# A change to a kernel

A Trainium2 kernel in raw Bass. Each change is traced through the code before it is run; then its result is given, and at the end why.

## The inputs

From the reference program:

~~~python
D_MODEL = 1024
BATCH = 1
SEQ = 1024
DEPTH = 1
CHUNK = 64
Q_BLOCK = 128
SGU_CHUNK = 128
HEAD_DIM = 64
D_ATTN = D_MODEL // 2
N_ATTN_HEADS = D_ATTN // HEAD_DIM
D_SGU = D_MODEL // 2
SGU_GROUP_DIM = 64
N_SGU_GROUPS = D_SGU // SGU_GROUP_DIM
D_MIX = D_ATTN + D_SGU
D_IN = 3 * D_ATTN + N_ATTN_HEADS + 2 * D_SGU
D_FF = -(-8 * D_MODEL // (3 * 256)) * 256
EPS = 1e-6
CTX_LEN = 256
GRID_W = 64
N_HEADS = 16
N_KV_HEADS = 4
GROUP = N_HEADS // N_KV_HEADS
HEAD_DIM_2 = D_MODEL // N_HEADS
ATTN_WIDTH = N_HEADS * HEAD_DIM_2
KV_WIDTH = N_KV_HEADS * HEAD_DIM_2
WINDOW = 128
ROPE_BASE = 10000.0
CONV_WIDTH = D_MODEL
CONV_SIZE = 3
N_EXPERTS = 16
EXPERT_FF = D_MODEL
CAPACITY_FACTOR = 2
N_MOD = 6
IN_WIDTH = ATTN_WIDTH + 2 * KV_WIDTH + 3 * CONV_WIDTH + 2 * D_MODEL
NEG_INF = -1e30
_drawn_inputs = setup_inputs
def setup_inputs(seed=0):
    out = dict(first_inputs(seed))
    for name, value in second_inputs(seed + 1).items():
        if name != "x":
            out[name + "_2"] = value
    return out
def setup_inputs(seed=0):
    import zlib
    import numpy as np
    out = dict(_drawn_inputs(seed))
    spreads = {}
    factors = {'sgu_ln_g': 4.874,
     'sgu_ln_b': 8.0,
     'ctx_2': 20.699,
     'b_mod_2': 3.038,
     'norm1_g_2': 7.39,
     'attn_sink_2': 8.0,
     'norm2_g_2': 51.621,
     'final_norm_g_2': 7.518,
     'c_ctx_2': 5.181,
     'w_proj_attn_2': 3.121}
    for name, (base, spread) in spreads.items():
        noise = np.random.default_rng([zlib.crc32(name.encode()), seed]).standard_normal(out[name].shape)
        drawn = base * np.exp(spread * noise) if base else spread * noise
        out[name] = jnp.asarray(drawn.astype(out[name].dtype))
    for name, factor in factors.items():
        out[name] = (out[name] * factor).astype(out[name].dtype)
    return out
~~~

## The kernel

This version passes the check below. Parts that the changes do not touch are left out, as marked.

~~~python
from contextlib import ExitStack
import numpy as np
import concourse.bass as bass
from concourse import mybir
F32 = mybir.dt.float32
F32R = mybir.dt.float32r
U32 = mybir.dt.uint32
ALU = mybir.AluOpType
ACT = mybir.ActivationFunctionType
AX = mybir.AxisListType
KB = 256
EPS = 1e-6
# ... lines 13 to 45 left out
SEM_OF = {event: sem for sem, events in SHARED.items() for event in events.split()}
# ... lines 47 to 61 left out
class Engine:
    def __init__(self, name, e, marks):
        self.name, self.e, self.marks, self.seen = name, e, marks, {}
        self.turn, self.freed, self.kept = 0, [None] * 8, ()
# ... lines 66 to 85 left out
    def bank(self, *freed_by):
        while self.turn % 8 in self.kept:
# ... lines 88 to 160 left out
):
    ctx = ExitStack()
    with ctx:
# ... lines 164 to 270 left out
        def w_split(n):
# ... lines 272 to 274 left out
            return tuple(s[:, o:o + nk * cols_].rearrange("p (k n) -> p k n", n=cols_) for o in (0, lo))
# ... lines 276 to 315 left out
        bank_of = {}
        def feat_group(pe, n, mt, h, rhs, sem, key, freed_by, ready=None):
            H, L = w_split(n)
            b = pe.bank(*freed_by)
            bank_of[(sem, *key)] = b
# ... lines 321 to 338 left out
        def ps(sem, *key):
            return PS[:, bank_of.get((sem, *key), 0), :]
        def turn4(pe, src, k0, m, sem, key, freed_by):
            b = pe.bank(*freed_by)
            bank_of[(sem, *key)] = b
# ... lines 344 to 596 left out
        def turn1(pe, s, c):
# ... lines 598 to 602 left out
            bank_of["p1_turned", s, c] = b
# ... lines 604 to 622 left out
        def turn_o1(pe, g):
# ... lines 624 to 626 left out
            bank_of["o1_turned", g] = b
# ... lines 628 to 631 left out
        def between1(pe, s, u0):
            p = s // 8
            for u in (4 * (s % 8) + u0, 4 * (s % 8) + u0 + 1):
# ... lines 635 to 643 left out
                if k == 0:
                    pe.take(6, *q1_out(g))
                    bank_of["q1_acc", g] = 6
# ... lines 647 to 766 left out
        def at_scaler(i):
            return "ACT DVE POOL".split()[i % 3]
# ... lines 769 to 781 left out
        def zu_scaler(i):
            return "ACT DVE".split()[i % 2]
# ... lines 784 to 788 left out
        def z_part(pe, s, i, kg):
            n = W_Z + 2 * s + kg
            H, L = w_split(n)
            if kg == 0:
                bank_of["z_acc", s, i] = pe.bank("z_out", s, i)
# ... lines 794 to 798 left out
        def z_pe(pe):
# ... lines 800 to 803 left out
            bank_of["o1_turned", 7] = b
# ... lines 805 to 813 left out
            for i0 in (0, 4):
# ... lines 815 to 817 left out
                if i0 == 0:
                    pe.wait_ge("ws_masked")
                    for g0 in (0, 4):
                        ev = ("ws_out_v", g0) if g0 else ("ws_out_a", g0)
                        b = pe.bank(*ev)
                        bank_of["ws_turned", g0] = b
# ... lines 824 to 911 left out
        def merge_pe(pe):
# ... lines 913 to 916 left out
            for g in range(8):
                b = pe.bank("sg_out", g)
                bank_of["sg_acc", g] = b
# ... lines 920 to 923 left out
            pe.kept = range(6)
# ... lines 925 to 927 left out
            pe.kept = ()
# ... lines 929 to 934 left out
        def merge_act(act):
# ... lines 936 to 947 left out
            for c in range(2):
                w_high(act, W_O + c + 2)
                if c:
                    for P in "P1 P2 P6 P7".split():
# ... lines 952 to 961 left out
        def merge_dve(dve):
# ... lines 963 to 981 left out
            for c in range(2):
                w_low(dve, W_O + c + 2)
                if c:
                    for P in "P1 P2 P6 P7".split():
                        gu_low(dve, 0, P)
# ... lines 987 to 1034 left out
        def mod_load(sp, q):
# ... lines 1036 to 1039 left out
            else:
                sp.wait_ge("xn2_turned", "T4", 3)
# ... lines 1042 to 1071 left out
        def mod_sum_pe(pe, n):
            b = pe.bank("mod_row", *MOD_PAIRS[n][1])
            pe.wait_ge("masks", "one")
            for a, (c, j) in enumerate(MOD_PAIRS[n]):
                bank_of["mod_sum", c, j] = b
# ... lines 1077 to 1089 left out
        GU_ORDER = "P1 P6 P2 P7 P5 P4 P3".split()
        GU_B = {"P1": "B11", "P2": "B21", "P3": "B22", "P4": "T4", "P5": "T1", "P6": "T2", "P7": "T3"}
        XN = {T: (rr(kb, 4, 512), rr(kb + 8, 4, 512)) for T, kb in (
            ("B11", 32), ("B21", 48), ("B22", 0), ("T1", 16), ("T2", 64), ("T3", 80), ("T4", 128))}
# ... lines 1094 to 1098 left out
        def xn_source(T, i):
            a, b = half512(0), half512(1)
            return {"B11": x1[:, i, a], "B21": x1[:, i, b], "B22": x1[:, i + 4, b], "T1": x1[:, i, a],
                    "T3": x1[:, i + 4, a], "T2": t2[i], "T4": x1[:, i, b]}[T]
        def xn_ready(T, i):
            if T[0] == "B":
                return "xt1_scaled", i + 4 * (T == "B22")
            return ("xt1_diff_v", i) if T == "T1" else ("xt1_diff_p", T, i)
# ... lines 1107 to 1112 left out
        def xn_diff_dve(dve, i):
            dve.wait_ge("xt1_scaled", i + 4)
            dve.wait_ge("xn2_turned", "B11", i)
            dve.tensor_tensor(x1[:, i, 0:512], x1[:, i + 4, 0:512], x1[:, i, 0:512], ALU.subtract).then_inc(*dve.did("xt1_diff_v", i))
        def xn_diff_pool(pool, T, i):
            a, b = half512(0), half512(1)
            pool.wait_ge("xt1_diff_v", i)
            if T == "T3":
                pool.tensor_tensor(x1[:, i + 4, a], x1[:, i + 4, b], x1[:, i + 4, a], ALU.subtract).then_inc(*pool.did("xt1_diff_p", T, i))
            elif T == "T2":
                pool.tensor_tensor(t2[i], x1[:, i + 4, b], x1[:, i, a], ALU.subtract).then_inc(*pool.did("xt1_diff_p", T, i))
            else:
                pool.wait_ge("xt1_diff_p", "T2", i)
                pool.wait_ge("xn2_turned", "B21", i)
                pool.tensor_tensor(x1[:, i, b], t2[i], x1[:, i, b], ALU.subtract).then_inc(*pool.did("xt1_diff_p", T, i))
        def turn_xn(pe, T, i):
            pe.wait_ge(*xn_ready(T, i))
            turn4(pe, xn_source(T, i), 0, 4, "xn2_turned", (T, i), ("xn2_low", T, i))
        def xn_high(act, T, i):
            act.wait_ge("xn2_turned", T, i)
            if T == "T4":
                act.wait_ge("xn2_turned", "T2", 3)
                act.wait_ge("xt1_scaled", 7)
                act.wait_ge("xt1_diff_p", "T4", 3)
            act.activation(XN[T][0][:, :, tile128(i)], turned("xn2_turned", T, i), ACT.Copy).then_inc(*act.did("xn2_high", T, i))
        def xn_low(dve, T, i):
            dve.wait_ge("xn2_high", T, i)
            dve.tensor_tensor(XN[T][1][:, :, tile128(i)], turned("xn2_turned", T, i),
                              XN[T][0][:, :, tile128(i)].bitcast(F32), ALU.subtract).then_inc(*dve.did("xn2_low", T, i))
        def gu_source(c, P):
            v = w_raw(W_GU + c)
            return {"P1": v[:, 0:4, 0:128], "P2": v[:, 4:8, 0:128], "P4": v[:, 4:8, 128:256], "P6": S_of["S2"],
                    "P7": S_of["S3"], "P5": S_of["S1"], "P3": S_of["S4"]}[P]
        def gu_split(c, P):
            n = (7 * c + GU_ORDER.index(P)) % 8
            kb = 16 + 16 * ((W_O + n // 4) % 2) + 4 * (n % 4)
            return tuple(piece(kb + a, 512, F32R).rearrange("p (k n) -> p k n", n=128) for a in (0, 2))
        def gu_high(act, c, P):
# ... lines 1151 to 1154 left out
            if P in ("P6", "P7", "P5", "P3"):
                act.wait_ge("gu_sum", c, {"P6": "S2", "P7": "S3", "P5": "S1", "P3": "S4"}[P])
            if m < 8:
                act.wait_ge(*w_done.get(W_O + 2 + m // 4, ("w_low", 0)))
            else:
                act.wait_ge("gu_acc", (m - 8) // 7, GU_ORDER[(m - 8) % 7])
            act.activation(gu_split(c, P)[0], gu_source(c, P), ACT.Copy).then_inc(*act.did("w_high", W_GU + c, P))
        def gu_low(dve, c, P):
            if c == 22:
                return
            H, L = gu_split(c, P)
            dve.wait_ge("w_high", W_GU + c, P)
            dve.tensor_tensor(L, gu_source(c, P), H.bitcast(F32), ALU.subtract).then_inc(*dve.did("w_low", W_GU + c, P))
            if P == "P3":
                dve.named("w_low", W_GU + c)
        def gu_sums(pool, c):
# ... lines 1171 to 1175 left out
            for S, P, a, b, op in (("S1", "P5", a21, a22, ALU.add), ("S2", "P6", S_of["S1"], a11, ALU.subtract),
                                   ("S3", "P7", a11, a21, ALU.subtract), ("S4", "P3", a12, S_of["S2"], ALU.subtract)):
# ... lines 1178 to 1184 left out
        def gu_product(pe, c, P):
            H, L = gu_split(c, P)
            Bh, Bl = XN[GU_B[P]]
            if P == "P2":
                bank_of["gu_acc", c, P] = bank_of["gu_acc", c, "P1"]
                pe.wait_ge("gu_silu", c, "s1")
            elif P == "P3":
                bank_of["gu_acc", c, P] = bank_of["gu_acc", c, "P5"]
                pe.wait_ge("gu_up", c, "C22")
            else:
                bank_of["gu_acc", c, P] = pe.bank(*{"P1": ("gu_silu", c, 0), "P6": ("gu_up", c, "U2"), "P7": ("gu_up", c, "U3"),
                                                    "P5": ("gu_up", c, "C12"), "P4": ("gu_up", c, "C21")}[P])
            pe.wait_ge("w_low", W_GU + c, P)
            pe.wait_ge("xn2_low", GU_B[P], 3)
            for k in range(4):
                t = mm3(pe, ps("gu_acc", c, P), (H[:, k, :], L[:, k, :]), (Bh[:, k, :], Bl[:, k, :]),
                        k == 0 and P not in ("P2", "P3"), k == 3, **(dict(skip_group_check=True) if P in ("P2", "P3") else {}))
            t.then_inc(*pe.did("gu_acc", c, P))
            if c == 21 and P in ("P5", "P3"):
                w_done[W_GU + 20 + (P == "P3")] = ("gu_acc", c, P)
        def gu_s1(c):
            return ar(120, 512) if c else sil[1]
        def gu_first(act, c):
            act.wait_ge("gu_acc", c, "P1")
            if c:
                act.wait_ge("gu_up", c - 1, "U2")
            act.activation(gu_s1(c), ps("gu_acc", c, "P1"), ACT.Copy).then_inc(*act.did("gu_silu", c, "s1"))
        def gu_silu0(act, c):
            act.wait_ge("gu_acc", c, "P2")
            if c:
                act.wait_ge("h_out", c - 1, 0)
            act.activation(sil[0], ps("gu_acc", c, "P2"), ACT.Silu).then_inc(*act.did("gu_silu", c, 0))
# ... lines 1217 to 1219 left out
        def gu_u2(dve, c):
            dve.wait_ge("gu_silu", c, "s1")
            dve.wait_ge("gu_acc", c, "P6")
            dve.tensor_tensor(u2, ps("gu_acc", c, "P6"), gu_s1(c), ALU.add).then_inc(*dve.did("gu_up", c, "U2"))
        def gu_u3(dve, c):
            dve.wait_ge("gu_up", c, "U2")
            dve.wait_ge("gu_acc", c, "P7")
            dve.tensor_tensor(u3, ps("gu_acc", c, "P7"), u2, ALU.add).then_inc(*dve.did("gu_up", c, "U3"))
        def gu_c22(dve, c):
            dve.wait_ge("gu_up", c, "U3")
            dve.wait_ge("gu_acc", c, "P5")
            if c >= 2:
                dve.wait_ge(f"h_st{c % 2}", c - 2)
            dve.tensor_tensor(ho[c % 2][:, 512:1024], ps("gu_acc", c, "P5"), u3, ALU.add).then_inc(*dve.did("gu_up", c, "C22"))
        def gu_c21(dve, c):
            dve.wait_ge("gu_acc", c, "P4")
            dve.tensor_tensor(ho[c % 2][:, 0:512], u3, ps("gu_acc", c, "P4"), ALU.subtract).then_inc(*dve.did("gu_up", c, "C21"))
        def gu_c12(dve, c):
            dve.wait_ge("gu_acc", c, "P3")
            if c:
                dve.wait_ge("h_out", c - 1, 1)
            dve.tensor_tensor(sil[1], ps("gu_acc", c, "P3"), u2, ALU.add).then_inc(*dve.did("gu_up", c, "C12"))
# ... lines 1242 to 1264 left out
        DN_ORDER = "P1 P2 P5 P6 P7 P4 P3".split()
        hs = [tuple(rr(32 + 4 * j + a, 512) for a in (0, 2)) for j in range(4)]
        ws = [tuple(rr(48 + 4 * j + a, 512) for a in (0, 2)) for j in range(4)]
# ... lines 1268 to 1276 left out
        H_RING = [(P, t, b) for P, b in (("P1", "A11"), ("P2", "A12"), ("P7", "A11"), ("P4", "A22")) for t in range(11)]
        W_RING = [(P, t, b) for P, b in (("P1", "B11"), ("P2", "B21"), ("P7", "B22")) for t in range(11)]
# ... lines 1279 to 1303 left out
        def w_ring_load(sp, j):
            (P, t, b), s_ = W_RING[j], ring_slot(j)
            if ring_before(j) is not None:
                P_, t_, _ = W_RING[ring_before(j)]
                sp.wait_ge("h_low", dn_step(P_, t_), "B")
                if P_ == "P1":
                    sp.wait_ge("x2_half", "T1", t_ // 4)
            sp.dma_start(w_slot[s_], w_block(b, t, 1)).then_inc(*sp.landed(f"wd_in{s_}", "d", j))
        ASIDE = [("S1", 0), ("S1", 1), ("S1", 2), ("S3", 0), ("S2", 0), ("S2", 1), ("S2", 2), ("T3", 0),
                 ("S3", 1), ("T3", 1), ("S3", 2), ("T3", 2)]
        SUM_AT = {("T1", 0): 4, ("T1", 1): 5, ("T1", 2): 11, ("S1", 0): 13, ("S1", 1): 17, ("S1", 2): 21, ("S3", 0): 25,
                  ("S2", 0): 28, ("S2", 1): 31, ("S2", 2): 34, ("T3", 0): 38, ("S3", 1): 42, ("T3", 1): 43,
                  ("S3", 2): 49, ("T3", 2): 51}
        places_aside = [dU3, shaped(piece(8, 2048, F32), (4, 512))]
        def aside_load(sp, S, c):
            n, (t0, m) = ASIDE.index((S, c)), CHUNKS[c]
            if n >= 2:
                sp.wait_ge("x2_half", *ASIDE[n - 2])
            if n == 1:
                sp.wait_ge("w_low", W_GU + 20)
            src = w_block("B12", t0, m) if S == "T3" else h_block({"S1": "A22", "S2": "A11", "S3": "A21"}[S], t0, m)
            sp.dma_start(places_aside[n % 2][:, 0:m, :], blocks(src)).then_inc(*sp.landed(f"aside{n % 2}", S, c))
        def h_free(j):
            return dn_step(*H_RING[ring_before(j)][0:2])
        def w_free(j):
            P, t, _ = W_RING[ring_before(j)]
            return max(dn_step(P, t), SUM_AT["T1", t // 4] if P == "P1" else 0)
        def aside_free(n):
            return SUM_AT[ASIDE[n - 2]] if n >= 2 else (6, 10)[n]
        def w_last_load(sp, t):
            if t >= 4:
                sp.wait_ge("h_low", dn_step("P3", t - 4), "B")
            else:
                sp.wait_ge("h_low", dn_step("P7", 10), "B")
            sp.dma_start(w_slot[t % 4], w_block("B22", t, 1)).then_inc(*sp.landed(f"wd_in{t % 4}", "last", t))
        def ffn_sp(sp):
            w_load(sp, W_GU + 1)
            w_load(sp, W_GU + 2)
            mod_load(sp, 0)
            mod_load(sp, 1)
            for c in range(1, 22):
                if c < 20:
                    w_load(sp, W_GU + c + 2)
                for q in mod_at(c):
                    mod_load(sp, q + 2)
            sp.wait_ge("rows_st")
            sp.wait_ge("w_low", W_GU + 21)
            for t in range(8):
                h_ring_load(sp, t)
                w_ring_load(sp, t)
        def down_sp(sp):
            sp.wait_ge("gu_acc", 21, "P7")
            sp.dma_start(t_all, blocks(w_block("B12", 0, 11))).then_inc(*sp.landed("ct_in"))
            for j in range(8, 10):
                h_ring_load(sp, j)
                w_ring_load(sp, j)
            sp.wait_ge("gu_acc", 21, "P4")
            sp.wait_ge("gu_up", 21, "C12")
            sp.wait_ge("h_st0", 20)
            sp.wait_ge("h_st1", 21)
            sp.dma_start(s_all, blocks(h_block("A21", 0, 11))).then_inc(*sp.landed("aside0"))
            for n in range(66):
                for k in range(12):
                    if aside_free(k) == n:
                        aside_load(sp, *ASIDE[k])
                for j in range(10, 44):
                    if h_free(j) == n:
                        h_ring_load(sp, j)
                    if j < 33 and w_free(j) == n:
                        w_ring_load(sp, j)
                if n == SUM_AT["T3", 2]:
                    sp.wait_ge("x2_half", "T3", 2)
                    w_load(sp, W_K2)
                if n == 54:
                    for t in range(4):
                        w_last_load(sp, t)
            w_load(sp, W_V2)
            for t in range(4, 11):
                w_last_load(sp, t)
            sp.wait_ge("h_low", 76, "B")
            sp.dma_start(sinT, sin_t).then_inc(*sp.landed("cs_in"))
            sp.wait_ge("md_turned", "x", 4, 4)
# ... lines 1386 to 1410 stand in the diff
                for m in mod_done(c - 1):
                    mod_sum_pe(pe, m)
        DN_TAKEN = {"P1": "dn_s1", "P2": "C11", "P5": "C22", "P6": "U2", "P7": "U3", "P4": "C21", "P3": "C12"}
        def dn_bank(P, i):
            return i + 4 * (P in ("P5", "P3"))
        def down_pe(pe):
            for P in DN_ORDER:
                added = P in ("P2", "P3")
                for t in range(11):
                    n = dn_step(P, t)
                    (ah, al), (bh, bl) = hs[n % 4], ws[n % 4]
                    pe.wait_ge("h_low", n, "B")
                    for i in range(4):
                        b = dn_bank(P, i)
                        if t == 0:
                            pe.take(b, *(("dn_s1", i) if P == "P1" else ("x2_half", DN_TAKEN[P], i)))
                        mm3(pe, PS[:, b, :], (ah[:, tile128(i)], al[:, tile128(i)]), (bh, bl), t == 0 and not added, t == 10,
                            **(dict(skip_group_check=True) if added else {})).then_inc(*pe.did("dn_acc", n, i))
                    if P == "P3" and 2 <= t < 6:
                        _, a, k0 = md_parts[t - 2]
                        pe.wait_ge("cx_shifted", a)
                        pe.turn = t - 2
                        turn4(pe, cx[:, a, :], k0, 4, "md_turned", ("c", a, k0), ("md_low", md_no["c", a, k0]))
# ... lines 1434 to 1451 stand in the diff
            act.activation(cc[:, 0, :], vcol(V_C), ACT.Silu).then_inc(*act.did("act_in", "silu_c0"))
            act.activation(cc[:, 1, :], vcol(V_CC), ACT.Silu).then_inc(*act.did("act_in", "silu_c"))
            for c in range(22):
                if c:
                    gu_first(act, c)
                gu_high(act, c + 1, "P1")
                gu_high(act, c + 1, "P6")
                if c:
                    gu_silu0(act, c)
                for P in "P2 P7 P5 P4 P3".split():
                    gu_high(act, c + 1, P)
                if c == 21:
                    for n in range(4):
                        dn_highs(act, n)
                gu_silu1(act, c)
                for m in mod_done(c - 1):
                    mod_row_act(act, m)
        def added(S, t):
            c = t // 4
            if S in ("T2", "T4", "S4"):
                return f"dn_add_{S[0]}{'0bc'[c]}", S, c
            return "x2_half", S, c
        def dn_source(n, x):
            P, t = DN_ORDER[n // 11], n % 11
            if x == "A":
                if P in ("P5", "P6", "P3"):
                    return s_all[:, t, :], added({"P5": "S1", "P6": "S2", "P3": "S4"}[P], t)
                j = H_AT[P, t]
                return h_slot[ring_slot(j)], added("S3", t) if P == "P7" else (f"h_in{ring_slot(j)}", "d", j)
            if P in ("P5", "P6", "P4"):
                return t_all[:, t, :], added({"P5": "T1", "P6": "T2", "P4": "T4"}[P], t)
            if P == "P3":
                return w_slot[t % 4], (f"wd_in{t % 4}", "last", t)
            j = W_AT[P, t]
            return w_slot[ring_slot(j)], added("T3", t) if P == "P7" else (f"wd_in{ring_slot(j)}", "d", j)
        def dn_highs(act, n):
            for x, ring in (("A", hs), ("B", ws)):
                v, ready = dn_source(n, x)
                act.wait_ge(*ready)
                if n >= 4:
                    act.wait_ge("dn_acc", n - 4, 3)
                else:
                    act.wait_ge("gu_acc", 21, "P1" if x == "A" else "P2")
                if x == "B" and n >= 66:
                    act.activation(ring[n % 4][0], v, ACT.Copy, scale=-1.0).then_inc(*act.did("h_high", n, x))
                else:
                    act.activation(ring[n % 4][0], v, ACT.Copy).then_inc(*act.did("h_high", n, x))
        def dn_lows(dve, n):
            for x, ring in (("A", hs), ("B", ws)):
                H, L = ring[n % 4]
                dve.wait_ge("h_high", n, x)
                if x == "B" and n >= 66:
                    dve.scalar_tensor_tensor(L, dn_source(n, x)[0], -1.0, H.bitcast(F32), ALU.mult, ALU.subtract).then_inc(
                        *dve.did("h_low", n, x))
                else:
                    dve.tensor_tensor(L, dn_source(n, x)[0], H.bitcast(F32), ALU.subtract).then_inc(*dve.did("h_low", n, x))
        def ring_rows(at_, P, ring, sem, c):
            t0, m = CHUNKS[c]
            js = [at_[P, t0 + a] for a in range(m)]
            return ring(ring_slot(js[0]), m), [(f"{sem}{ring_slot(j)}", "d", j) for j in js]
        def dn_sum(dve, S, c):
            t0, m = CHUNKS[c]
            sv, tv, aside = s_all[:, t0:t0 + m, :], t_all[:, t0:t0 + m, :], None
            if S != "T1":
                aside = places_aside[ASIDE.index((S, c)) % 2][:, 0:m, :]
            if S == "T1":
                v, ready = ring_rows(W_AT, "P1", w_ring, "wd_in", c)
                out_, a, b, op = tv, v, tv, ALU.subtract
                ready.append(("ct_in",))
            elif S == "S1":
                out_, a, b, op, ready = sv, sv, aside, ALU.add, []
            elif S == "S2":
                out_, a, b, op, ready = sv, aside, sv, ALU.subtract, [("h_low", dn_step("P5", t0 + m - 1), "A")]
            else:
                v, ready = ring_rows(H_AT, "P7", h_ring, "h_in", c) if S == "S3" else ring_rows(W_AT, "P7", w_ring, "wd_in", c)
                out_, a, b, op = v, v, aside, ALU.subtract
            for event in ready:
                dve.wait_ge(*event)
            if S != "T1":
                dve.wait_ge(f"aside{ASIDE.index((S, c)) % 2}", S, c)
            dve.tensor_tensor(out_, a, b, op).then_inc(*dve.did("x2_half", S, c))
        def dn_negate(act, c):
            t0, m = CHUNKS[c]
            v = t_all[:, t0:t0 + m, :]
            act.wait_ge("h_low", dn_step("P6", t0 + m - 1), "B")
            act.activation(v, v, ACT.Copy, scale=-1.0).then_inc(*act.did("dn_neg", "T4", c))
        SQ_ORDER = [(0, i) for i in range(4)] + [(1, i) for i in range(4, 8)] + [(0, i) for i in range(4, 8)] + [(1, i) for i in range(4)]
        SQ_READY = {(0, 0): "C11", (1, 4): "C22", (0, 4): "C21", (1, 0): "C12"}
        def sq_buf(c, i):
            return x2_sq[SQ_ORDER.index((c, i)) % 2]
        def dn_squares(act, c, tiles):
            for i in tiles:
                q = SQ_ORDER.index((c, i))
                act.wait_ge("x2_half", SQ_READY[c, i // 4 * 4], i % 4)
                if q >= 2:
                    act.wait_ge("h2_sum", *SQ_ORDER[q - 2])
                square(act, x2[:, i, half512(c)], ssq[:, i, c:c + 1], "x2", i, c, junk=sq_buf(c, i))
        def down_act(act):
            for n in range(4, 77):
                dn_highs(act, n)
                if n in (38, 42, 45):
                    dn_negate(act, (38, 42, 45).index(n))
                if n == 57:
                    w_high(act, W_K2)
                if n == 13:
                    for i in range(4):
                        act.wait_ge("dn_acc", 10, i)
                        act.activation(dU2[:, i, :], PS[:, i, :], ACT.Copy).then_inc(*act.did("dn_s1", i))
                if n in (26, 28):
                    dn_squares(act, 0, (n - 26, n - 25))
                if n == 36:
                    act.wait_ge("cx_in")
                    for a in range(2):
                        for z in range(2):
                            square(act, cx[:, a, half512(z)], ssqc[:, a, z:z + 1], "cx", a, z, junk=ar(94, 512))
                if n == 38:
                    root_of(act, ssumc, "cx")
                if n in (63, 65):
                    dn_squares(act, 1, (n - 59, n - 58))
                if n == 70:
                    dn_squares(act, 0, range(4, 8))
                if n == 71:
                    h2_root(act, 1)
                if n >= 73:
                    md_high(act, *md_parts[n - 73], hch)
        def ffn_dve(dve):
            inverse_of(dve, ssum[:, 0:4], rs8[:, 0:4], "x1", 0)
            xt1_scale(dve, 0)
            xt1_scale(dve, 1)
            x1_mean(dve, 1)
# ... lines 1582 to 1601 stand in the diff
                gu_u3(dve, c)
                for P in "P7 P5".split():
                    gu_low(dve, c + 1, P)
                gu_c22(dve, c)
                gu_low(dve, c + 1, "P4")
                for q in qs[1:-2]:
                    mod_add(dve, q)
                if c == 21:
                    dn_lows(dve, 0)
                    dn_lows(dve, 1)
                gu_c21(dve, c)
                if c == 21:
                    dn_lows(dve, 2)
                gu_low(dve, c + 1, "P3")
                for q in qs[2:-1]:
                    mod_add(dve, q)
                gu_c12(dve, c)
                if c == 21:
                    dn_lows(dve, 3)
                for q in qs[-1:]:
                    mod_add(dve, q)
                if c == 19:
                    rows_dve(dve)
        def h2_sum(dve, c, i):
            dve.wait_ge("act_junk~", "x2", i, c)
            dve.wait_ge(("sqrow_b" if c else "sqrow_a"))
            dve.tensor_tensor_reduce(out=sq_buf(c, i), in0=sq_buf(c, i), in1=sqB if c else sqA, scale=1.0, scalar=0.0,
                                     op0=ALU.mult, op1=ALU.add, accum_out=ssq2[:, i, c:c + 1]).then_inc(*dve.did("h2_sum", c, i))
        def h2_mean(dve, h):
            s4 = slice(4 * h, 4 * h + 4)
            dve.wait_ge("h2_sum", 1 - h, 4 * h + 3)
            sums4(dve, 4 * h, True)
            sums4(dve, 4 * h, True, q2s, ssq2)
            dve.wait_ge("dve_order~")
            dve.tensor_scalar(q2e[:, s4], ssum[:, s4], EPS / 1024, EPS * EPS, ALU.mult, ALU.add).then_inc(*dve.did("dve_order~"))
            dve.wait_ge("dve_order~")
            dve.scalar_tensor_tensor(q2s[:, s4], q2s[:, s4], 1.0 / 1024, q2e[:, s4], ALU.mult, ALU.add).then_inc(*dve.did("mean", "h2", h))
        def h2_root(act, h):
            root_of(act, q2s[:, 4 * h:4 * h + 4], "h2", h)
        def h2_inverse(dve, h):
            inverse_of(dve, q2s[:, 4 * h:4 * h + 4], rs8[:, 4 * h:4 * h + 4], "h2", h)
        def dn_result(dve, what):
            for i in range(4):
                if what == "C11":
                    dve.wait_ge("dn_acc", dn_step("P2", 10), i)
                    dve.wait_ge("x1_back", "first")
                    xs = x2[:, i, half512(0)]
                    dve.tensor_tensor(xs, PS[:, i, :], xs, ALU.add).then_inc(*dve.did("x2_half", "C11", i))
                elif what == "U2":
                    dve.wait_ge("dn_acc", dn_step("P6", 10), i)
                    dve.wait_ge("dn_s1", i)
                    dve.tensor_tensor(dU2[:, i, :], dU2[:, i, :], PS[:, i, :], ALU.subtract).then_inc(*dve.did("x2_half", "U2", i))
                elif what == "U2_in":
                    dve.wait_ge("x2_half", "U2", i)
                    dve.wait_ge("x1_back", "second")
                    xs = x2[:, i, half512(1)]
                    dve.tensor_tensor(xs, xs, dU2[:, i, :], ALU.add).then_inc(*dve.did("x2_half", "U2_in", i))
                elif what == "U3":
                    dve.wait_ge("dn_acc", dn_step("P7", 10), i)
                    dve.wait_ge("x2_half", "U2", i)
                    dve.tensor_tensor(dU3[:, i, :], PS[:, i, :], dU2[:, i, :], ALU.add).then_inc(*dve.did("x2_half", "U3", i))
                elif what == "U3_in":
                    dve.wait_ge("x2_half", "U3", i)
                    dve.wait_ge("x1_back", "last")
                    xs = x2[:, i + 4, half512(1)]
                    dve.tensor_tensor(xs, xs, dU3[:, i, :], ALU.add).then_inc(*dve.did("x2_half", "U3_in", i))
                elif what == "U3_in0":
                    dve.wait_ge("x2_half", "U3", i)
                    dve.wait_ge("x1_back", "last")
                    xs = x2[:, i + 4, half512(0)]
                    dve.tensor_tensor(xs, xs, dU3[:, i, :], ALU.add).then_inc(*dve.did("x2_half", "U3_in0", i))
                elif what == "C22":
                    dve.wait_ge("x2_half", "U3_in", i)
                    xs = x2[:, i + 4, half512(1)]
                    dve.wait_ge("dn_acc", dn_step("P5", 10), i)
                    dve.tensor_tensor(xs, xs, PS[:, i + 4, :], ALU.subtract).then_inc(*dve.did("x2_half", "C22", i))
                elif what == "C21":
                    dve.wait_ge("x2_half", "U3_in0", i)
                    xs = x2[:, i + 4, half512(0)]
                    dve.wait_ge("dn_acc", dn_step("P4", 10), i)
# ... lines 1682 to 1733 left out
        def ffn_pool(pool):
            for i in range(4):
                xn_diff_pool(pool, "T3", i)
                xn_diff_pool(pool, "T2", i)
            for i in range(4):
                xn_diff_pool(pool, "T4", i)
# ... lines 1740 to 1748 left out
            pool.wait_ge("gu_acc", 21, "P3")
# ... lines 1750 to 1753 left out
        def dn_add(pool, S, c):
            t0, m = CHUNKS[c]
            if S == "T2":
                pool.wait_ge("h_low", dn_step("P5", t0 + m - 1), "B")
                v, src = t_all[:, t0:t0 + m, :], w_block("B22", t0, m)
            elif S == "T4":
                pool.wait_ge("dn_neg", "T4", c)
                v, src = t_all[:, t0:t0 + m, :], w_block("B21", t0, m)
            else:
                pool.wait_ge("h_low", dn_step("P6", t0 + m - 1), "A")
# ... lines 1764 to 1766 left out
        def down_pool(pool):
# ... lines 1768 to 1776 left out
            for c in range(3):
                dn_add(pool, "T2", c)
# ... lines 1779 to 1781 left out
            for c in range(3):
                dn_add(pool, "T4", c)
# ... lines 1784 to 1790 left out
            pool.wait_ge("h_low", dn_step("P4", 10), "B")
# ... lines 1792 to 1893 left out
        def kc_pe(pe, mt):
            H, L = w_split(W_K2)
            b = pe.bank("kc_out_v" if mt else "kc_out_a")
            bank_of["kc_acc", mt] = b
# ... lines 1898 to 1902 left out
        def v2_pe(pe, n):
# ... lines 1904 to 1906 left out
            bank_of["v2_acc", n] = b
# ... lines 1908 to 2157 left out
        def turn2(pe, s, c):
# ... lines 2159 to 2161 left out
            bank_of["p2_turned", s, c] = b
# ... lines 2163 to 2181 left out
        def sums2(pe, g):
# ... lines 2183 to 2185 left out
            bank_of["o2_sums", g] = b
# ... lines 2187 to 2234 left out
        def p2_evacuate(e, s, c):
# ... lines 2236 to 2240 left out
            p = PS[:, bank_of.get(("p2_turned", s, c), 4), 0:512 if c < 2 else 256].rearrange("p (k n) -> p k n", n=128)
# ... lines 2242 to 2495 left out
        def out2_part(pe, i, c, k0, k1):
            if k0 == 0:
                bank_of["o2p_acc", i, c] = pe.bank("x3_gated", i, c)
# ... lines 2499 to 2506 left out
        def out2_pe(pe):
            pe.turn = 0
            for what, i, *part in ROUTE:
# ... lines 2510 to 2515 left out
                elif what == "route":
                    b = pe.bank("lg_out", i)
                    bank_of["lg_acc", i] = b
# ... lines 2519 to 2524 left out
                elif what == "choose":
                    b = pe.bank("lg_shifted", i)
                    bank_of["lg_turned", i] = b
                    pe.wait_ge("lg_out", i)
                    pe.transpose(PS[:, b, 0:16], lgT[0:16, :], ident[0:16, 0:16]).then_inc(*pe.did("lg_turned", i))
                elif what == "pair":
                    if i == 0:
                        b = pe.bank("top", 0)
                        bank_of["aff_turned",] = b
                        pe.kept = (b,)
                    pe.wait_ge("softmax", i + 4)
                    pe.transpose(PS[0:32, bank_of["aff_turned",], tile128(i)], aff2[:, i, :], ident).then_inc(*pe.did("aff_turned", i))
# ... lines 2537 to 2636 left out
        def e_split(n):
# ... lines 2638 to 2643 left out
            return tuple(s[:, o:o + 2048].rearrange("p (k n) -> p k n", n=1024) for o in (0, 2048))
# ... lines 2645 to 2688 left out
        def router_pe(pe):
            b = pe.bank("top_taken")
            bank_of["top_turned",] = b
# ... lines 2692 to 2695 left out
            bank_of["top_reversed",] = b
            pe.kept = ()
# ... lines 2698 to 2744 left out
        def expert_product(pe, n, lhs, what, e, freed_by):
            banks = [pe.bank(freed_by, e, c) for c in range(2)]
            for c in range(2):
                bank_of["e_acc", what, e, c] = banks[c]
# ... lines 2749 to 3046 left out
def _rope_tables():
# ... lines 3048 to 3051 left out
    ang = np.concatenate([row, row, col, col], axis=1).T
# ... lines 3053 to 3055 left out
def kernel(**inputs):
# ... lines 3057 to 3072 left out
    got = tuple(r.results[0][f"out_{i}_dram"] for i in range(len(_OUTS)))
    return got[0]
~~~

## The check

Each version is built for the chip and then run in the instruction-level simulator with its race detector on. The run must end, and the outputs must be finite and agree with the reference within bounds. A version can fail by a data race, a semaphore race, a deadlock, NaN or inf, wrong values, a read of memory that it has not written, or a refusal by the build. The simulator fills memory that was never written with NaN and refuses most reads of bytes that still belong to an earlier tile.

## Change 1, to the kernel above

~~~diff
--- before.py
+++ after.py
@@ -1386,25 +1386,26 @@
             sp.wait_ge("h2_sum", 1, 3)
             sp.dma_start(cosT, cos_t).then_inc(*sp.landed("cs_in"))
         def ffn_pe(pe):
-            for i in range(4):
-                turn_xn(pe, "B11", i)
-                turn_xn(pe, "B21", i)
-            for i in range(4):
-                turn_xn(pe, "B22", i)
+            for T in ("B11", "B21"):
+                for i in range(4):
+                    turn_xn(pe, T, i)
             gu_product(pe, 0, "P1")
-            for i in range(4):
-                turn_xn(pe, "T1", i)
             gu_product(pe, 0, "P2")
-            for i in range(4):
-                turn_xn(pe, "T3", i)
+            for T in ("T1", "T3"):
+                for i in range(4):
+                    turn_xn(pe, T, i)
+            gu_product(pe, 0, "P5")
             for i in range(4):
                 turn_xn(pe, "T2", i)
             gu_product(pe, 0, "P7")
-            gu_product(pe, 0, "P5")
-            for i in range(4):
-                turn_xn(pe, "T4", i)
-            for P in "P6 P4 P3".split():
-                gu_product(pe, 0, P)
+            gu_product(pe, 0, "P6")
+            pe.kept = tuple(bank_of["gu_acc", 0, P] for P in ("P5", "P7", "P6"))
+            for T in ("T4", "B22"):
+                for i in range(4):
+                    turn_xn(pe, T, i)
+            pe.kept = ()
+            gu_product(pe, 0, "P4")
+            gu_product(pe, 0, "P3")
             for c in range(1, 22):
                 for P in GU_ORDER:
                     gu_product(pe, c, P)
@@ -1434,18 +1435,14 @@
             pe.turn = 0
         def ffn_act(act):
             root_of(act, ssum[:, 4:8], "x1", 1)
-            for i in range(4):
-                xn_high(act, "B11", i)
-                xn_high(act, "B21", i)
+            for T in ("B11", "B21"):
+                for i in range(4):
+                    xn_high(act, T, i)
             for P in "P5 P4 P3".split():
                 gu_high(act, 0, P)
-            for i in range(4):
-                xn_high(act, "B22", i)
             gu_first(act, 0)
-            for i in range(4):
-                xn_high(act, "T1", i)
             gu_silu0(act, 0)
-            for T in "T3 T2 T4".split():
+            for T in "T1 T3 T2 T4 B22".split():
                 for i in range(4):
                     xn_high(act, T, i)
             act.wait_ge("setup_vec")
@@ -1582,20 +1579,23 @@
             xt1_scale(dve, 2)
             xt1_scale(dve, 3)
             inverse_of(dve, ssum[:, 4:8], rs8[:, 4:8], "x1", 1)
+            for T in ("B11", "B21"):
+                for i in range(4):
+                    xn_low(dve, T, i)
             for i in range(4):
-                xn_low(dve, "B11", i)
-                xn_low(dve, "B21", i)
                 xt1_scale(dve, 4 + i)
                 xn_diff_dve(dve, i)
             for P in "P5 P4 P3".split():
                 gu_low(dve, 0, P)
-            for T in "B22 T1 T3 T2 T4".split():
+            for T in "T1 T3 T2 T4 B22".split():
                 for i in range(4):
                     xn_low(dve, T, i)
             for c in range(22):
                 qs = mod_at(c)
+                if c == 0:
+                    gu_low(dve, 1, "P1")
                 gu_u2(dve, c)
-                for P in "P1 P6 P2".split():
+                for P in "P1 P6 P2".split()[c == 0:]:
                     gu_low(dve, c + 1, P)
                 for q in qs[0:1]:
                     mod_add(dve, q)
~~~

### Trace

1. Hunks in order.
 - `ffn_pe`: the turns become B11 ×4, B21 ×4, P1, P2, T1, T3, P5, T2, P7, P6, then T4 and B22 under `pe.kept`, then P4, P3. B22's turns move from third to last. It touches all eight PSUM banks, `xn2_turned` and `gu_acc`.
 - `ffn_act`: `xn_high` runs B11 then B21. `gu_first` and `gu_silu0` move ahead of B22 and T1. The later order is T1 T3 T2 T4 B22.
 - `ffn_dve`: all B11/B21 lows run before `xt1_scale(4+i)` and the diffs. B22's lows go last. `gu_low(1, "P1")` moves ahead of `gu_u2(0)`, and `[c == 0:]` drops it from the loop for c = 0 only.

2. Are the sources still intact when turned late? T1 is x1[i,a], rewritten by `xn_diff_dve` after `dve.wait_ge("xn2_turned", "B11", i)`. T4 is x1[i,b], rewritten by Pool after `pool.wait_ge("xn2_turned", "B21", i)`. T3 rewrites x1[i+4,a] and T2 writes `t2[i]`. B22 is x1[i+4,b], which the diffs only read. No printed diff overwrites it, so a late turn reads the right values after `("xt1_scaled", i + 4)`.

3. Banks, numbering the first as 0. B11 takes 0–3, B21 takes 4–7. P1 takes 0 (freed by the B11 0 low), and P2 adds in 0. T1 takes 1–4; T3 takes 5, 6, 7, 0, where bank 0 awaits `("gu_silu", 0, 0)`. P5 takes 1 (after the T1 0 low). T2 takes 2–5. P7 takes 6 and P6 takes 7. `kept` is (1, 6, 7).
 T4 then takes 0, 2, 3, 4, skipping 1. B22 takes 5, then 0, 2, 3, skipping 6, 7 and 1. P4 takes 4 after the B22-independent T4 3 low. P3 adds in bank 1. At c = 1: P1 takes 5, P6 6, P7 7, P5 0, P4 1. Bank 1 awaits C12 of c = 0, which reads P3, so the sharing is closed.

4. Can the PE and DVE wait on each other? DVE frees P5, P7 and P6 only in its c loop, after every low. The T4 and B22 turns need only banks freed by xn2_low events earlier in DVE's list (T3 3, T2 0–3, T4 0–2), because 1, 6 and 7 are skipped. DVE then reaches U2 (P6), U3 (P7) and C22 (P5), all issued by PE before T4. P3 waits C22, and C21 waits P4, issued before P3. No cycle.

5. Do the early products have weights? P1, P2, P6 and P7 are split in the merge (`for P in "P1 P2 P6 P7".split()`). P5, P4 and P3 are split by `gu_high(act, 0, P)` before `gu_first`, with DVE's lows before the T lows. P2 waits `("gu_silu", 0, "s1")`; ACT does `gu_first` without needing T1 or B22. T3 3 needs `gu_silu0`, which ACT issues before its T1 high. Closed.

6. Accumulation: P1/P2 have no other tensor in bank 0 between them. P5 starts bank 1 with `k == 0` set; P3 comes with the flag off. Between them bank 1 is skipped, so no turn clears its bits. The Trainium skill's PSUM page says a 1- or 2-byte transpose clears the bank's bits and that `first_mm` clears the whole bank; avoiding bank 1 keeps the bits set. C22 reads P5 before P3 adds, through `pe.wait_ge("gu_up", c, "C22")`. Closed.

7. Weight ring at c = 1: `gu_split(1, "P1")` has m = 7 and slot 7, first use, with `w_done` of W_O + 3 awaited. P6 has m = 8 and awaits P1 of c = 0. P2 (m = 9) awaits P6, P7 (10) awaits P2, P5 (11) awaits P7, P4 (12) awaits P5, P3 (13) awaits P4. Each names the slot's former user, so the changed PE order at c = 0 is harmless. ACT's P2 high waits only on P6, already issued before T4.
 The early `gu_low(1, "P1")` waits `("w_high", W_GU + 1, "P1")`, which ACT reaches at c = 0 after its highs; SP's `w_load(W_GU + 1)` stands before the mod loads. No cycle is printed.

8. Do results land in memory still being read? U2, U3 and C22 follow the B22 3 low on DVE, hence every turn. `gu_s1(0)` is `sil[1]`, and `ar(120, 512)` serves only c ≥ 1, after P3 of c = 0. `sil[0]` and `sil[1]` were already written before the T1 and T3 turns finished, so x1 was live beside them then. Now they may be written beside `xt1_scale(4..7)` too; the placement of `sil` and of that scale's input is left out.

9. Which waits relied on T4 being the last turn? `mod_load` has `sp.wait_ge("xn2_turned", "T4", 3)`. B22's four turns now follow that event, still reading x1[4..7, 512:1024]. If the first mod buffers lay over those rows, the DMA would race. The destination lines are left out. T4's sources are x1[0..3, b], and T1's are x1[0..3, a]; a buffer over x1[0..3] is fully released by T4 3. The printed lines do not place the buffers over rows 4–7. Suspicion stays open but unproved.

10. XN regions: B22 at kb 0–16, T1 at 16–32, T4 at 128–144 are distinct. `xn_high` for T4 retains its waits on T2 3, scaled 7 and diff T4 3. T1's high formerly followed scaled 7 through B22; now T1 i itself follows `xt1_diff_v` i. No printed overlap makes that unsafe.

11. DVE's diffs now follow all B11/B21 lows, which need only turns and highs that ACT issues first; ACT needs no diff there. Pool follows `xt1_diff_v`. Counts per engine rise in issue order, and no increment was added or dropped: `gu_low(1, "P1")` occurs once.

12. Weighing: banks, flags, ring slots and waits all close. The riskiest new access is the late B22 turn, whose banks are closed by `pe.kept` and whose source is closed against the diffs; the mod load released by T4 3 is the remaining possible race. The forecast is a pass, with a data race as the main alternative.

Verdict before the run: it passes the check (chance of passing: 66 in 100).

### Result

The version passed the check. It also gave the right result on a Trainium2 chip.

## Why change 1 passed

A near version deadlocked:

~~~text
DeadlockException: Deadlock detected!
simulate(): machine quiescent with 60 timeline(s) still parked — deadlock:
  core 0 I-13446: parked on SemWait { wait: SyncWait { sync_type: semaphore, id: 163, ant_name: Some("s_gu_up"), wait_mode: sem_ge_imm, wait_value: Some(5), wait_reg: None }, receive_overhead_ns: 29 }
  core 0 I-13465:
~~~

From that version to this one:

~~~diff
--- before.py
+++ after.py
@@ -1400,7 +1400,9 @@
             gu_product(pe, 0, "P7")
             gu_product(pe, 0, "P6")
+            pe.kept = tuple(bank_of["gu_acc", 0, P] for P in ("P5", "P7", "P6"))
             for T in ("T4", "B22"):
                 for i in range(4):
                     turn_xn(pe, T, i)
+            pe.kept = ()
             gu_product(pe, 0, "P4")
             gu_product(pe, 0, "P3")
~~~

The version holds because the late turns skip the three PSUM banks whose products DVE has not yet read.

With the first bank counted as 0, P5 sits in bank 1, P7 in 6 and P6 in 7. P5's bank is released by `("gu_up", c, "C12")`, and `gu_c12` begins with `dve.wait_ge("gu_acc", c, "P3")`. The PE issues P3 only after the T4 and B22 turns. `pe.kept = tuple(bank_of["gu_acc", 0, P] for P in ("P5", "P7", "P6"))` sends T4 to banks 0, 2, 3, 4 and B22 to 5, 0, 2, 3.

Without that line T4 takes 0, then 1. The second T4 turn waits for C12. In DVE's order U2, U3, C22, C21, C12 that is the fifth `gu_up` event, which fits the message's `s_gu_up` wait for 5. I-13446 is likely that PE wait; the message names no engine. DVE stops at the T4 lows, so it never reaches `gu_c12`. B22 would next have met banks 6 and 7, held for U3 and U2 (not run).

The deciding rule comes from the code: an in-order PE stream must not wait for a bank whose release depends on its own later product or turn. The body of `bank` is left out, but the message fits this reading.

The trace in hindsight. Steps 3 and 4 decided it. Step 3 recounts correctly: "`kept` is (1, 6, 7)", T4 in 0, 2, 3, 4, B22 in 5, 0, 2, 3, P4 in 4. Step 4 gives the real reason, that those banks are released only in DVE's c loop, after every low.

Step 8 is false, as regards `sil[0]` and T1, in "`sil[0]` and `sil[1]` were already written before the T1 and T3 turns finished". In the old order the T1 turns stood before P2 on the PE, and `gu_silu0` waits for P2, so `sil[0]` was written after the T1 turns.

Steps 8 and 9 rested on left-out placements. The passing run settles both doubts, the mod load released by T4 3 included, for the simulator; the chip run gave right values.

To carry over. When transposes are moved between products that share a ring of PSUM banks, list each bank's release event and check that no turn waits for an event that needs that turn, or a product or turn issued later on the same PE stream. Check that the banks held back include every bank with such an event that a turn would otherwise take.
